# A change to a kernel

A Trainium2 kernel in raw Bass. Each change is traced through the code before it is run; then its result is given, and at the end why.

## The inputs

From the reference program:

~~~python
D_MODEL = 2048
BATCH = 1
SEQ = 256
DEPTH = 1
HEAD_DIM = 64
Q_CHUNK = 128
A_CONFIGS = ((128, 1), (512, 4), (2048, 16))
N_A_GROUPS = len(A_CONFIGS)
A_HEADS_PER_GROUP = 4
A_HEADS = N_A_GROUPS * A_HEADS_PER_GROUP
A_BLOCK = 128
B_HEADS = 8
MOBA_BLOCK = 256
MOBA_TOPK = 3
C_KV_HEADS = 3
C_GROUP = 4
C_HEADS = C_KV_HEADS * C_GROUP
CMP_STRIDE = 16
CMP_LEN = 2 * CMP_STRIDE
CMP_HIDDEN = 128
SLC_BLOCK = 64
SLC_TOPN = 16
WIN = 512
FORCE_SCORE = 1e9
N_HEADS = A_HEADS + B_HEADS + C_HEADS
MIX_WIDTH = N_HEADS * HEAD_DIM
A_WIDTH = 3 * A_HEADS * HEAD_DIM
B_WIDTH = 3 * B_HEADS * HEAD_DIM
C_Q_WIDTH = C_HEADS * HEAD_DIM
C_KV_WIDTH = 6 * C_KV_HEADS * HEAD_DIM
C_GATE_WIDTH = 3 * C_HEADS
IN_WIDTH = A_WIDTH + B_WIDTH + C_Q_WIDTH + C_KV_WIDTH + C_GATE_WIDTH
D_FF = 5632
CONV_WIDTH = 3
N_BUCKETS = 32
T5_MAX_DIST = 2048
EPS = 1e-6
NEG = -1e30
Q_SCALE = HEAD_DIM ** -0.5
PLE_DIM = 256
RMS_EPS = 1e-6
N_HEADS_2 = 16
QK_NOPE_DIM = 128
QK_ROPE_DIM = 64
Q_BLOCK = 128
def setup_inputs(seed=0):
    out = dict(first_inputs(seed))
    for name, value in second_inputs(seed + 1).items():
        if name != "x":
            out[name + "_2"] = value
    return out
def setup_inputs(seed=0):
    import zlib
    import numpy as np
    out = dict(_drawn_inputs(seed))
    spreads = {}
    factors = {'b_gate_2': 8.0,
     'q_norm_2': 4.885,
     'kv_norm_2': 3.661,
     'b_rg_a_2': 64.0,
     'b_rg_x_2': 63.598,
     'ple_norm_2': 25.015,
     'conv_b_2': 5.594,
     'ffn_norm_2': 2.708}
    for name, (base, spread) in spreads.items():
        noise = np.random.default_rng([zlib.crc32(name.encode()), seed]).standard_normal(out[name].shape)
        drawn = base * np.exp(spread * noise) if base else spread * noise
        out[name] = __import__('jax').numpy.asarray(drawn.astype(out[name].dtype))
    for name, factor in factors.items():
        out[name] = (out[name] * factor).astype(out[name].dtype)
    return out
~~~

## The kernel

This version passes the check below. Parts that the changes do not touch are left out, as marked.

~~~python
import concourse.bass as bass
from concourse import mybir
from contextlib import ExitStack
S = 256
# ... lines 5 to 11 stand in the diff
VEC = [("norm_attn", 16), ("norm_mlp", 16), ("norm_final", 16), ("attn_norm_2", 16), ("q_norm_2", 6),
       ("kv_norm_2", 4), ("ffn_norm_2", 16), ("ple_norm_2", 16), ("final_norm_2", 16), ("conv_w", 264),
# ... lines 14 to 16 left out
def offsets(table):
    at, out = 0, {}
# ... lines 19 to 26 left out
        self.sem, self.n, self.at = sem, 0, at
    def up(self, key=None, by=1):
        self.n += by
        if key is not None:
            self.at[key] = (self.sem, self.n)
        return self.sem, by
    def now(self):
        return self.sem, self.n
class Waits:
    def __init__(self, eng):
        self.eng, self.seen = eng, {}
    def wait_ge(self, sem, value):
        if value > self.seen.get(id(sem), 0):
            self.seen[id(sem)] = value
            self.eng.wait_ge(sem, value)
class Quiet:
    def then_inc(self, sem, by):
        return self
# ... lines 45 to 50 left out
class Slot:
    def __init__(self, ap, mark=None):
        self.ap, self.mark, self.free = ap, mark, []
class Ring:
    def __init__(self, slots):
        self.slots, self.i = slots, 0
    def next(self):
        s = self.slots[self.i % len(self.slots)]
        self.i += 1
        return s
def program(nc, D, out):
    fp32, f32r = mybir.dt.float32, mybir.dt.float32r
    u32, i32 = mybir.dt.uint32, mybir.dt.int32
    ALU, ACT, AX = mybir.AluOpType, mybir.ActivationFunctionType, mybir.AxisListType.X
    base = ExitStack()
    def keep(name, cols, dt=fp32):
        return base.enter_context(nc.sbuf_tensor(name, [128, cols], dt))
    def tiles(ap):
        return ap.rearrange("p (k t) -> p k t", t=S)
    XT = tiles(keep("XT", 16 * S)[:, :])
    hcat = keep("hcat", 32 * S, f32r)[:, :].rearrange("p (k c t) -> p k c t", c=2, t=S)
    H = hcat[:, :, 0, :], hcat[:, :, 1, :]
    raw_sb = keep("raw", NRAW * COLS)
    sph, spl = keep("sph", NSPL * COLS, f32r), keep("spl", NSPL * COLS, f32r)
    vec, cst, ones, nrm, sqs = (
        keep("vec", NVEC), keep("cst", NCST), keep("ones", 128), keep("nrm", 2 * S), keep("sqs", 2 * S))
    banks = [base.enter_context(nc.psum_tensor(f"ps{i}", [128, 512], fp32)) for i in range(8)]
    at = {}
    def mark(name):
        return Mark(base.enter_context(nc.semaphore(name)), at)
    P, A, V, G = mark("pe_done"), mark("act_done"), mark("dve_done"), mark("pool_done")
    x_in = [mark(f"x_in{c}") for c in range(4)]
    cst_in, vec_in, small_in, toe_out = mark("cst_in"), mark("vec_in"), mark("small_in"), mark("toe_out")
# ... lines 84 to 93 stand in the diff
    PP, PS, PT, PO = Ring(bank[0:2]), Ring(bank[2:4]), Ring(bank[4:6]), Ring(bank[6:8])
    SQ = Ring([Slot(sqs[:, i * S:(i + 1) * S]) for i in range(2)])
# ... lines 96 to 101 left out
    def cc(name):
        a, b = COFF[name]
        return cst[:, a:b]
    names, lins = [0], {}
# ... lines 106 to 108 left out
    def allocator(stack):
        def alloc(cols, dt=fp32):
            return stack.enter_context(nc.sbuf_tensor(f"t_{new()}", [128, cols], dt))[:, :]
        return alloc
    steps, pieces = [], []
    def step(*s):
        steps.append(s)
# ... lines 116 to 118 left out
        for _ in gen:
            pass
    def piece(src, cut=1, view=None, after=()):
        n, parts = src.free_size(), src.shape[0]
        pieces.append({"src": src, "view": view or (lambda ap: ap[0:parts, 0:n]), "after": list(after),
                       "cut": cut, "n": n})
        return len(pieces) - 1
    flip = [0]
    def turn():
        flip[0] ^= 1
        return "A" if flip[0] else "V"
    def linT(srcs, x, xk, kind, n=0, ks=None, made=None, **more):
        s = PP.next()
        L = {"id": new(), "form": "T", "kind": kind, "n": n, "x": x, "xk": xk, "o": [s.ap[:, 0:S]],
             "before": [list(s.free)], "parts": [], **more}
        lins[L["id"]] = L
        kt = sum(w.free_size() // 128 for w in srcs)
        L["ks"], k = list(ks or range(kt)), 0
        for q, src in enumerate(srcs):
            p, nk = piece(src), src.free_size() // 128
            L["parts"].append((p, k, nk))
            k += nk
            L["kt"] = kt
            step("take", p)
            step("lin", L, q, 0)
            step("give", p)
            if k == kt:
                L["end"] = [("used", p)]
                L["xt"] = xt[n] if kind in ("res", "pg") else None
                step("evac", L, 0)
                s.free = [("fr" if kind in ("fy2", "pg", "cmpkv") else "ev", L["id"], 0)]
                if made:
                    made(0, ("ev", L["id"], 0))
            yield
    def linN(srcs, x, xk, cols, kind, n=0, pool=(), made=None, **more):
        two = [PP.next(), PP.next()]
        L = {"id": new(), "form": "N", "kind": kind, "n": n, "x": x, "xk": xk, "cols": cols,
             "o": [s.ap[:, 0:cols] for s in two], "before": [list(s.free) for s in two], "parts": [], **more}
        lins[L["id"]] = L
        kt = sum(w.free_size() // cols for w in srcs)
        L["kt"], k = kt, 0
        for q, src in enumerate(srcs):
            p, nk = piece(src, 2 if q in pool else 1), src.free_size() // cols
            L["parts"].append((p, k, nk))
            step("take", p)
            for i in range(2):
                step("lin", L, q, i)
                if k + nk == kt:
                    L["end"] = [("mm", L["id"]), ("used", p)]
                    step("evac", L, i)
                    two[i].free = [("ev", L["id"], i)]
                    if made:
                        made(i, ("ev", L["id"], i))
            step("give", p)
            k += nk
            yield
    def halved(w, n):
        h = w.shape[2] // 2
        return [w[n, :, 0:h], w[n, :, h:2 * h]]
    def squares(src, nkt, ring=None):
        s = PS.next()
        return {"id": new(), "src": src, "nkt": nkt, "k": 0, "slot": s, "before": list(s.free), "ring": ring or SQ}
    def sq(Q, key):
        b = Q["ring"].next()
        step("sq", Q, Q["k"], key, b.ap, list(b.free))
        b.free = [("sqm", Q["id"], Q["k"])]
        Q["k"] += 1
    def rmsnorm(src, gain, nkt, keys, NT, pair=None, dst=None, first=0, sums=None, then=None):
        Q = sums or squares(src, nkt, NT)
# ... lines 188 to 192 left out
        made, late = [], []
# ... lines 194 to 217 left out
        def made(i, key):
            xt[n] = key
# ... lines 220 to 222 left out
    xt = [("x", c // 4) for c in range(16)]
    st = ExitStack()
    al = allocator(st)
# ... lines 226 to 232 left out
    SB = Ring([Slot(al(S)) for _ in range(7)])
    PB = Ring([Slot(al(S)) for _ in range(3)])
    NT = Ring(PB.slots + SB.slots[0:2])
# ... lines 236 to 255 left out
        s.free = [("toe_sb", v)]
    tb = [None] * 24
    def make_bias(head, slot, after=()):
# ... lines 259 to 270 left out
    def to_q(n, slot, after=()):
        def made(_, key):
            tq[slot] = key
        return linT(halved(D["w_in"], n), H, ht, "q", n, made=made, slot=slot, after=list(after))
    def to_k(w, n, slot, after=()):
        def made(_, key):
            tk[slot] = key
        return linT(halved(w, n), H, ht, "k", n, made=made, slot=slot, after=list(after))
    def to_v(n, at_, after=()):
        def made(i, key):
            tv[at_, i] = tv[at_ + 128, i] = key
# ... lines 282 to 296 left out
        s.free = [("hid", br)]
        hid_free[:] = [("cw2", br)]
        o.free = [("cmp", br)]
# ... lines 300 to 329 left out
        s.free = [("pct", i)]
# ... lines 331 to 354 left out
        now = [None]
# ... lines 356 to 384 left out
        parts = []
# ... lines 386 to 399 left out
            for n, tile in enumerate(job["tiles"]):
# ... lines 401 to 447 left out
        step("halves", ("os", tile), H, tile, oT[:, tile, :], [ot[tile]] + h_free)
# ... lines 449 to 463 left out
    sums = squares(XT, 16)
# ... lines 465 to 471 left out
    al = allocator(st)
    share(5, 2, 1)
    FF = []
    for _ in range(2):
        f = al(16 * S, f32r).rearrange("p (k c t) -> p k c t", c=2, t=S)
        FF.append(Slot((f[:, :, 0, :], f[:, :, 1, :])))
# ... lines 478 to 483 stand in the diff
        for m in (n, 44 + n):
            b = CA.next()
            go(linT(halved(D["w_up"], m), H, h2, "up", m, made=lambda i, key, b=b: got.append((b, key)),
                    buf=b.ap, bfree=list(b.free)))
        (a_buf, a_key), (g_buf, g_key) = got
        step("glu", n, a_buf.ap, g_buf.ap, a_key, g_key)
# ... lines 490 to 495 stand in the diff
        for n in range(16):
            go(residual([D["w_down"][n, :, c * COLS:c * COLS + m * 128]], f.ap, keys, n))
# ... lines 498 to 500 left out
        f.free = [("P", f"down{c}")]
    before = None
    for c in range(6):
        f, keys = FF.next(), []
# ... lines 505 to 511 left out
        before = (c, f, keys)
    sums = squares(XT, 16)
    down(*before, sums)
    again = squares(XT, 16, NT)
    xt = rmsnorm(XT, "norm_final", 16, xt, NT, dst=XT, sums=sums, then=again)
# ... lines 517 to 519 left out
    al = allocator(st)
# ... lines 521 to 524 left out
    al = allocator(st2)
# ... lines 526 to 530 left out
    SB = Ring([Slot(al(S)) for _ in range(4)])
    PB = Ring([Slot(al(S)) for _ in range(3)])
# ... lines 533 to 535 left out
        b.free = [(e, "block2") for e in "PAVG"]
    RS = Ring([Slot([al(S) for _ in range(4)]) for i in range(2)])
    RO = Ring([Slot(al(S)) for _ in range(2)])
    NT = Ring([Slot(Y[:, i, :]) for i in range(10, 16)])
# ... lines 540 to 543 left out
        def made(_, key):
            lt[k] = key
# ... lines 546 to 575 left out
        rw.free = [("rg", j)]
        s.free = [("rec_r", j)]
        yt[j] = ("y", j)
        sr.free = [yt[j]]
# ... lines 580 to 586 left out
    to = [None] * 16
# ... lines 588 to 591 left out
        keys, after = [], list(hb.free)
        def made(i, key):
            keys.append(key)
# ... lines 595 to 638 left out
    al = allocator(st2)
# ... lines 640 to 654 left out
        g.free = [gk[1]]
# ... lines 656 to 666 left out
        g.free = [gk[1]]
        step("halves", ("ms", n), OQ, n, M[:, n, :], [gk[1], ("P", "oq")])
        tms.append(("ms", n))
    sums = squares(XT, 16)
    for n in range(16):
        go(residual(halved(D["w_out_2"], n), OQ, tms, n))
        if n:
            sq(sums, xt[n - 1])
    step("fence", "peer")
# ... lines 676 to 695 stand in the diff
    til = al(32).bitcast(u32).rearrange("p (c k) -> p c k", c=2)
# ... lines 697 to 706 stand in the diff
    def to_pq(n):
        def made(_, key):
# ... lines 709 to 729 stand in the diff
        step("score", n, s.ap, list(s.free), tpq[2 * h:2 * h + 2], b.ap, list(b.free))
        s.free = [("sc", n)]
# ... lines 732 to 736 left out
        b.free = [("top", tag)]
        yield 2 * n
    def select(n):
        b = SC.slots[0]
        for c in range(2):
            yield from top16((n, c), tvl[:, c, :], til[:, c, :], b.ap[:, c * 128:(c + 1) * 128], 128, ("sc", n))
        b.free = [("top", (n, 1))]
        step("cand", n)
        yield from top16((n, 2), bv, bc, cand.rearrange("p a b -> p (a b)"), 256, ("cand", n))
        step("split_c", n)
        for c in range(2):
            step("pick_i", n, c)
# ... lines 749 to 771 stand in the diff
                while spent * count < total * n:
                    cost = next(side, None)
                    if cost is None:
                        break
                    spent += cost
# ... lines 777 to 864 stand in the diff
        g = GB.next()
# ... lines 866 to 868 left out
        g.free = [xt[n]]
# ... lines 870 to 877 left out
        made = []
# ... lines 879 to 924 left out
    def done(key):
        return at.get(key, (None, 0)) if counting[0] or key is None else at[key]
# ... lines 927 to 930 left out
    def sync_program(e, q):
# ... lines 932 to 940 left out
        for s in steps:
# ... lines 942 to 948 left out
            elif k == "toe":
                a, b = TOE[s[1]]
                q.wait_ge(*done(("toe_sb", s[1])))
                e.dma_start(D["toe"][a:b, :], toe[0:b - a, s[1], :]).then_inc(*toe_out.up(("toe", s[1]), 16))
            elif k == "load_rw":
# ... lines 954 to 956 left out
                e.dma_start(ap, D["w_rg"][j]).then_inc(*rw_in[m].up(("rw", j), 16))
            elif k == "load_sk":
# ... lines 959 to 971 stand in the diff
                _, c, key = s
                q.wait_ge(*done(key))
                e.dma_start(out[512 * c:512 * c + 512, :].rearrange("(k p) t -> p k t", p=128),
                            fin[:, 4 * c:4 * c + 4, :]).then_inc(*out_done.up(("out", c), 16))
        q.wait_ge(*done(("out", 3)))
    def tensor_program(e, q):
        for s in steps:
            k = s[0]
            if k == "lin":
                _, L, part, i = s
# ... lines 982 to 1104 left out
            elif k == "back":
# ... lines 1106 to 1108 left out
                for n, u in enumerate(job["parts"]):
# ... lines 1110 to 1118 left out
                    for b in range(i + 1):
                        ins = e.matmul(u["out"], lhsT=u["v"][b], rhs=u["pb"].ap[:, b * 128:(b + 1) * 128],
                                       start=br is None and b == 0, stop=br != 0 and b == i)
                    ins.then_inc(*P.up(("o", job["id"], n)))
            elif k == "rec":
# ... lines 1124 to 1127 left out
                    q.wait_ge(*done(x))
# ... lines 1129 to 1143 stand in the diff
                q.wait_ge(*done(("sk",)))
                for x in before:
                    q.wait_ge(*done(x))
                for c in range(2):
                    m = 2 * h + c
                    q.wait_ge(*done(keys[c]))
                    ins = e.matmul(ap[:, c * 128:(c + 1) * 128], lhsT=pq[:, m, i * 128:(i + 1) * 128],
                                   rhs=sk[:, m * 128:(m + 1) * 128], start=True, stop=True)
                ins.then_inc(*P.up(("score", n)))
            elif k == "embed":
                _, c, j, p, ap, before = s
                a = spl_ap[pieces[p]["spl"]]
                q.wait_ge(*done(("lo", p)))
                for x in before:
                    q.wait_ge(*done(x))
                for n in range(2):
# ... lines 1160 to 1173 stand in the diff
                    q.wait_ge(*done((x, s[1])))
    def scalar_program(e, q):
        def evac(L, i):
            kind, n, o, ev = L["kind"], L["n"], L["o"][i], ("ev", L["id"], i)
            if kind == "q":
                q.wait_ge(*done(L["end"][i]))
                for x in L["after"]:
                    q.wait_ge(*done(x))
                e.activation(qT[:, L["slot"], :], o, ACT.Copy, scale=0.125).then_inc(*A.up(ev))
            elif kind == "v" and L["eng"][i] == "A":
                q.wait_ge(*done(L["end"][i]))
# ... lines 1185 to 1229 left out
            elif kind == "yr":
# ... lines 1231 to 1235 left out
                e.activation(Y[:, n, :], Y[:, n, :], ACT.Tanh, scale=0.7978845608028654).then_inc(*A.up(("yr3", n)))
            elif kind == "sig":
                q.wait_ge(*done(L["end"][i]))
                q.wait_ge(*done(("vec",)))
# ... lines 1240 to 1245 stand in the diff
                    q.wait_ge(*done(x))
                e.activation(L["g"], o, ACT.Sigmoid).then_inc(*A.up(("fr", L["id"], 0)))
        for s in steps:
# ... lines 1249 to 1344 left out
            elif k == "mla_o" and s[4] == "A":
                _, h, ap, key, eng, after = s
                q.wait_ge(*done(key))
# ... lines 1348 to 1363 stand in the diff
                for x in before:
                    q.wait_ge(*done(x))
                e.activation(b, ap[:, 0:256], ACT.Copy).then_inc(*A.up(("sc", n)))
            elif k == "expert":
                n = s[1]
                i, h = heads_order[n]
# ... lines 1370 to 1381 stand in the diff
                e.activation(emb[:, 4 * c + j, :], ap[:, 0:S], ACT.Copy).then_inc(*A.up(("emb", 4 * c + j)))
            mark_here(A, "A", s)
            if k == "fence":
                for x in "PVG":
                    q.wait_ge(*done((x, s[1])))
    def vector_program(e, q):
        def window(what, src):
            kind, kv = what // 3, what % 3
            v = src.rearrange("p (n r) -> p r n", r=16)
            for a in range(2):
                pe = peT[0:64, kind, 16 * a:16 * a + 16].unsqueeze(2).to_broadcast([64, 16, 15])
                ins = e.tensor_tensor(tpe[0:64, 16 * a:16 * a + 16, kv, :], v[:, :, a:a + 15], pe, ALU.add)
                ins.then_inc(*V.up(("win", what)))
        def evac(L, i):
            kind, n, o, ev = L["kind"], L["n"], L["o"][i], ("ev", L["id"], i)
# ... lines 1397 to 1405 left out
                e.tensor_copy(vN[:, i, L["at"]:L["at"] + 256], o).then_inc(*V.up(ev))
# ... lines 1407 to 1431 left out
                e.tensor_copy(L["dst"], o).then_inc(*V.up(ev))
# ... lines 1433 to 1436 left out
                e.tensor_copy(L["dst"][:, i, :], o).then_inc(*V.up(ev))
# ... lines 1438 to 1442 left out
                e.tensor_tensor(L["dst"], o, cc("cos"), ALU.mult).then_inc(*V.up())
                e.tensor_tensor(L["sw"], L["sw"], cc("sin"), ALU.mult).then_inc(*V.up())
                q.wait_ge(*V.now())
                e.tensor_tensor(L["dst"], L["dst"], L["sw"], ALU.add).then_inc(*V.up(ev))
# ... lines 1447 to 1483 left out
        for s in steps:
# ... lines 1485 to 1514 left out
                e.tensor_tensor(N["pair"][1][:, n, :], o, N["pair"][0][:, n, :].bitcast(fp32), ALU.subtract
                                ).then_inc(*V.up(("nl", N["id"], n)))
# ... lines 1517 to 1622 left out
                        e.tensor_scalar(b, b, c[:, 7:8], job["gate"], ALU.mult, ALU.mult
                                        ).then_inc(*V.up(("p", id_, n)))
# ... lines 1625 to 1732 left out
            elif k == "pick_i":
# ... lines 1734 to 1742 left out
                e.tensor_reduce(e1[:, 16 * c:16 * c + 16], oh[c], AX, ALU.add).then_inc(*V.up(("e1", n, c)))
            elif k == "expert":
                n = s[1]
                i, h = heads_order[n]
                hs = slice(16 * h, 16 * h + 16)
                g = gat[:, i, hs]
                q.wait_ge(*done(("e1", n, 1)))
# ... lines 1750 to 1757 stand in the diff
                q.wait_ge(*done(("ge", n)))
# ... lines 1759 to 1803 stand in the diff
                    q.wait_ge(*done((x, s[1])))
    def gpsimd_program(e, q):
        for s in steps:
            k = s[0]
            if k == "split" and pieces[s[1]]["cut"] == 2:
                p = pieces[s[1]]
                h, l = spl_ap[p["spl"]]
# ... lines 1811 to 1843 stand in the diff
                    q.wait_ge(*done((x, s[1])))
    programs = (sync_program, tensor_program, scalar_program, vector_program, gpsimd_program)
    for fn in programs:
# ... lines 1847 to 1854 stand in the diff
        block = base.enter_context(nc.Block())
# ... lines 1856 to 1870 left out
def constants():
# ... lines 1872 to 1875 left out
    ident = np.eye(128, dtype=f)
    mask = np.where(np.arange(256)[None, :] <= 128 + p[:, None], 0.0, NEG).astype(f)
    half = 32
# ... lines 1879 to 1883 left out
    end = np.arange(15) * 16 + 31
# ... lines 1885 to 1891 stand in the diff
    large = 16 + (np.log(nf / f(16)) / f(math.log(2048 / 16)) * f(16)).astype(np.int32)
# ... lines 1893 to 1899 left out
def layout(inp):
    import numpy as np
    g = {k: np.asarray(v) for k, v in inp.items()}
    def tiles(w, c=128):
        k, n = w.shape
        return np.ascontiguousarray(w.reshape(k // 128, 128, n // c, c).transpose(2, 1, 0, 3)).reshape(
            n // c, 128, (k // 128) * c)
# ... lines 1907 to 1932 left out
    at = 0
    for name, n in (("w_cq", 768), ("w_ckv", 512), ("w_kr", 64), ("w_xr", 2048),
                       ("w_yr", 2048), ("w_ga", 2048), ("w_gr", 2048)):
        part = w[:, at:at + n]
# ... lines 1937 to 1945 left out
    for name in ("w_attn_o", "w_rnn_o", "w_out", "w_peer_q", "w_ple_gate", "w_ple_proj"):
        d[name + ("_2" if name == "w_out" else "")] = tiles(g[name + "_2"][0])
    d["w_ple_proj"] = np.ascontiguousarray(
# ... lines 1949 to 1958 stand in the diff
    import numpy as np
    import concourse.bacc as bacc
    from concourse.bass_utils import run_bass_kernel_spmd as run
    nc = bacc.Bacc("TRN2", target_bir_lowering=False, num_devices=1)
# ... lines 1963 to 1970 stand in the diff
    r = run(nc, [arrays], core_ids=[0])
    return np.ascontiguousarray(r.results[0]["out_0"].T)[None]
~~~

## The check

Each version is built for the chip and then run in the instruction-level simulator with its race detector on. The run must end, and the outputs must be finite and agree with the reference within bounds. A version can fail by a data race, a semaphore race, a deadlock, NaN or inf, wrong values, a read of memory that it has not written, or a refusal by the build. The simulator fills memory that was never written with NaN and refuses most reads of bytes that still belong to an earlier tile.

## Change 1, to the kernel above

~~~diff
--- before.py
+++ after.py
@@ -5,7 +5,6 @@
 NRAW = 5
 NSPL = 4
 COLS = 1024
-UD = 1536
 NEG = -1e30
 LOW = -3.0e38
 THREE = ((0, 0), (0, 1), (1, 0))
@@ -84,10 +83,10 @@
     raw_in = [mark(f"raw_in{i}") for i in range(NRAW)]
     rw_in = [mark(f"rw_in{i}") for i in range(2)]
     sk_in, pp_in, out_done = mark("sk_in"), mark("pp_in"), mark("out_done")
-    dense_out = [mark(f"dense_out{i}") for i in range(2)]
-    rows_in = [mark(f"rows_in{i}") for i in range(16)]
-    vrow_in = [mark(f"vrow_in{i}") for i in range(5)]
-    pick_in = [mark(f"pick_in{i}") for i in range(6)]
+    zero_out = mark("zero_out")
+    park_out = [mark(f"park_out{i}") for i in range(2)]
+    gate_out = [mark(f"gate_out{i}") for i in range(2)]
+    gated_in_ = [mark(f"gated_in{i}") for i in range(3)]
     raw_ap = [raw_sb[:, i * COLS:(i + 1) * COLS] for i in range(NRAW)]
     spl_ap = [(sph[:, i * COLS:(i + 1) * COLS], spl[:, i * COLS:(i + 1) * COLS]) for i in range(NSPL)]
     bank = [Slot(b[:, :]) for b in banks]
@@ -478,6 +477,8 @@
     FF = Ring(FF)
     CA = Ring([Slot(al(S)) for _ in range(6)])
     NT = Ring([Slot(al(S)) for _ in range(5)])
+    zero = al(1024)
+    step("zero", zero)
     h2 = rmsnorm(XT, "norm_mlp", 16, xt, NT, pair=H, sums=sums)
     def up(n, f, k, keys, before):
         got = []
@@ -490,6 +491,8 @@
         g_buf.free = [("glu", n)]
         step("halves", ("ff", n), f.ap, k, a_buf.ap, [("glu", n)] + before)
         a_buf.free = [("ff", n)]
+        if n < 32:
+            step("clear", n, zero, ("ff", n))
         keys.append(("ff", n))
     def down(c, f, keys, sums=None):
         m = len(keys)
@@ -676,20 +679,24 @@
     st2.close()
     st.close()
     outer, st = ExitStack(), ExitStack()
-    emb = tiles(allocator(outer)(16 * S))
+    ppq = allocator(outer)(4 * S, f32r).rearrange("p (k c t) -> p k c t", c=2, t=S)
+    PQ = ppq[:, :, 0, :], ppq[:, :, 1, :]
     al = allocator(st)
     share(4, 1, 3)
-    sk = al(2048)
-    UT = 2048 - UD
-    xn = al(2 * UT).rearrange("p (i c) -> p i c", i=2)
-    acc = al(2048)
-    pqs = al(16 * S)
-    pq = tiles(pqs)
-    eidx, epos = (al(256).bitcast(i32).rearrange("p (i k) -> p i k", i=2) for _ in range(2))
-    gat, actv, elem = (al(256).rearrange("p (i k) -> p i k", i=2) for _ in range(3))
+    work = al(6144)
+    sk, pq = work[:, 0:2048], tiles(work[:, 2048:6144])
+    acc = al(4096).rearrange("p (i c) -> p i c", i=2)
+    epos = al(256).bitcast(i32).rearrange("p (i k) -> p i k", i=2)
+    gat = al(256).rearrange("p (i k) -> p i k", i=2)
     SC = Ring([Slot(al(256))])
     s2 = Ring([Slot(al(256)) for _ in range(2)])
-    ST = Ring([Slot(al(512), i) for i in range(2)])
+    ST = Ring([Slot(al(1024).rearrange("p (g t) -> p g t", t=S), i) for i in range(2)])
+    CB = Ring([Slot(al(S)) for _ in range(3)])
+    CQ = []
+    for _ in range(4):
+        f = al(2 * S, f32r).rearrange("p (c t) -> p c t", c=2)
+        CQ.append(Slot((f[:, 0, :], f[:, 1, :])))
+    CQ = Ring(CQ)
     cand = al(256).rearrange("p (a b) -> p a b", a=16)
     oh = [al(256).rearrange("p (a b) -> p a b", a=16) for _ in range(2)]
     tvl, tfl = (al(32).rearrange("p (c k) -> p c k", c=2) for _ in range(2))
@@ -697,10 +704,9 @@
     bv, bf, e1 = al(16), al(32), al(32)
     bc, bd = al(16).bitcast(u32), al(32).bitcast(u32)
     hsm = al(8)
-    n5 = tiles(al(UT // 128 * S))
-    big = [al(2048) for _ in range(3)]
+    ppT = [al(S) for _ in range(2)]
     NT = Ring([Slot(pq[:, i, :]) for i in range(5)])
-    t_n5 = rmsnorm(XT, "ffn_norm_2", 16, xt, NT, pair=H, dst=n5, first=UD // 128, sums=sums)
+    t_n5 = rmsnorm(XT, "ffn_norm_2", 16, xt, NT, pair=H, sums=sums)
     step("load_sk")
     step("mark", "pq")
     tpq = [None] * 16
@@ -709,21 +715,17 @@
             tpq[n] = key
         return linT(halved(D["w_peer_q"], n), H, t_n5, "copy", n, made=made, dst=pq[:, n, :],
                     after=[("P", "pq"), ("V", "pq")], eng="A")
-    stored = {}
-    def dense(c):
-        def made(i, key):
-            b = ST.next()
-            step("store", c, i, key, lins[key[1]], b.ap, b.mark, list(b.free))
-            b.free = [("dense", c, i)]
-            stored[b.mark] = ("dense", c, i)
-        return linN([D["u_dense"][c, :, j:j + COLS] for j in range(0, 4 * UD, COLS)], H, t_n5, 512, "none", c,
-                    (2,), made=made)
-    def natural(i):
-        s = PT.next()
-        step("natural", i, s.ap, list(s.free), t_n5[UD // 128:])
-        s.free = [("xn", i)]
-    heads_order = [(i, h) for i in range(2) for h in range(8)]
-    tpart = {}
+    now = [None]
+    def scores_of(e):
+        if e % 4 == 0:
+            now[0] = ST.next()
+        b = now[0]
+        def made(_, key):
+            if e % 4 == 3:
+                step("park", e // 4, b.ap, b.mark, key)
+                b.free = [("park", e // 4)]
+        return linT(halved(D["u_dense"], e), H, t_n5, "gelu", e, made=made, dst=b.ap[:, e % 4, :], after=list(b.free))
+    heads_order = [(i, h) for h in range(8) for i in range(2)]
     def score(n):
         i, h = heads_order[n]
         s, b = PS.next(), SC.next()
@@ -749,23 +751,15 @@
             yield 768
         step("expert", n)
         yield 768
-    per = 2048 // UT
-    rows_u = Ring([Slot(b[:, j * UT:(j + 1) * UT], n * per + j) for n, b in enumerate(big + [acc]) for j in range(per)])
-    slot_of = {}
-    def experts_in(n):
-        for k in range(16):
-            if 0 <= n < 16:
-                s = slot_of[n, k]
-                step("dot", n, k, s.ap)
-                s.free = [("dot", n, k)]
-            if 0 <= n + 1 < 16:
-                s = slot_of[n + 1, k] = rows_u.next()
-                step("urow", n + 1, k, s.ap, s.mark, list(s.free))
-            yield UT if n >= 0 else 0
-    def together(main, side):
+        step("scatter", n)
+    def heads_in():
+        for n in range(16):
+            score(n)
+            yield from select(n)
+    def together(main, side, share_of):
         spent, n = 0, 0
-        total = 256 * UT + 16 * (5 * 512 + 3 * 768)
-        count = sum(m[1] for m in main)
+        total = 16 * (5 * 512 + 3 * 768)
+        count = share_of * sum(m[1] for m in main)
         for gen, _ in main:
             for _ in gen:
                 n += 1
@@ -777,88 +771,65 @@
         go(side)
     go(to_pq(0))
     go(to_pq(1))
-    for i in range(2):
-        natural(i)
-    def heads_in():
-        for n in range(18):
-            if n < 16:
-                score(n)
-            if n:
-                yield from experts_in(n - 2)
-            if n < 16:
-                yield from select(n)
-    main = [(to_pq(n), 2) for n in (2, 3)]
-    for n in range(7):
-        main += [(to_pq(2 * n + j), 2) for j in (4, 5) if n < 6] + [(dense(n), UD // 256)]
-    main += [(dense(n), UD // 256) for n in range(7, 32)]
-    together(main, heads_in())
-    written = list(stored.values())
-    rows_v = Ring([Slot(b, j) for j, b in enumerate([pqs[:, 0:2048], pqs[:, 2048:4096]] + big)])
-    for n, b in enumerate(rows_v.slots):
-        b.free = [("score", 15)] if n < 2 else [("dot", 15, 15)]
-    vslot = {}
-    def pick(n, k):
-        step("pick", n, k, 2 + k // 4 if n == 0 else n % 2, written)
-    def fetch(g):
-        if g < 256:
-            s = vslot[g] = rows_v.next()
-            step("vrow", g, s.ap, s.mark, list(s.free))
-    def experts_out(n):
-        parts = 1 if n else 4
-        w = 16 // parts
-        for k in range(16):
-            if k % w == 0:
-                step("coef", n, k, w)
-            s = vslot[16 * n + k]
-            step("axpy", n, k, s.ap, k // w * w, merged)
-            s.free = [("axpy", n, k)]
-            fetch(16 * n + k + len(rows_v.slots))
-            if n < 15 and k < 8:
-                pick(n + 1, 2 * k)
-                pick(n + 1, 2 * k + 1)
-    ppT = [o.rearrange("p a b -> p (a b)") for o in oh]
-    step("mark", "n5")
-    def embedding():
-        step("load_pp")
-        for k in range(2):
-            step("halves", ("pp", k), H, k, ppT[k], [("pp_in",), ("P", "n5")])
-        for c in range(4):
-            p = piece(D["w_ple_proj"][c])
+    together([(to_pq(n), 2) for n in range(2, 16)] + [(scores_of(e), 2) for e in range(128)], heads_in(), 0.6)
+    step("load_pp")
+    for k in range(2):
+        step("halves", ("pp", k), PQ, k, ppT[k], [("pp_in",)])
+    GA = Ring([Slot([work[:, 2048 * i + 1024 * j:2048 * i + 1024 * j + 1024].rearrange("p (g t) -> p g t", t=S)
+                     for j in range(2)], i) for i in range(3)])
+    for b in GA.slots:
+        b.free = [("score", 15)]
+    group = {}
+    def gated_in(g):
+        if g < 32:
+            b = group[g] = GA.next()
+            step("gated_in", g, b.ap, b.mark, list(b.free))
+    gated_in(0)
+    gated_in(1)
+    before = [list(s.free) for s in bank]
+    step("mark", "u_done")
+    for e in range(128):
+        if e % 4 == 0:
+            gated_in(e // 4 + 2)
+        b, t, c = group[e // 4], CB.next(), CQ.next()
+        step("gated", e, [x[:, e % 4, :] for x in b.ap], t.ap, list(t.free), c.ap, list(c.free))
+        b.free = [("gm", e)]
+        t.free = [("c", e)]
+        for half in range(2):
+            p = piece(D["peer_v"][128 * e:128 * e + 128, COLS * half:COLS * half + COLS])
             step("take", p)
-            for j in range(4):
-                s = PP.next()
-                step("embed", c, j, p, s.ap, list(s.free))
-                s.free = [("emb", 4 * c + j)]
+            step("values", e, half, p, c.ap, before if e == 0 else [])
             step("give", p)
-    def merge(i):
-        sums = squares(XT, 16) if i else None
-        for c in range(16):
-            s = PT.next()
-            step("merge", i, c, s.ap, list(s.free), xt[c])
-            xt[c] = ("merge", i, c)
-            s.free = [xt[c]]
-            if i and c:
-                sq(sums, xt[c - 1])
-        return sums
-    merged = [("dot", 15, 15)]
-    for k in range(len(rows_v.slots)):
-        fetch(k)
-    for k in range(16):
-        pick(0, k)
-    for n in range(16):
-        experts_out(n)
-        if n == 0:
-            embedding()
-        if n % 8 == 7:
-            sums = merge(n // 8)
-            merged = [("tr", n // 8, 15)]
+        c.free = [("used", p)]
+    for half in range(2):
+        for i in range(2):
+            for cb in (2 * half, 2 * half + 1):
+                step("summed", i, cb, bank[4 * i + cb].ap, turn(), p - 1 + half)
+                bank[4 * i + cb].free = [("sum", i, cb)]
+    sums = squares(XT, 16)
+    for c in range(16):
+        s = PT.next()
+        step("merge", c, s.ap, list(s.free), xt[c])
+        xt[c] = ("merge", c)
+        s.free = [xt[c]]
+        if c:
+            sq(sums, xt[c - 1])
     fence()
     st.close()
     st = ExitStack()
     al = allocator(st)
+    emb = tiles(al(16 * S))
     GB = Ring([Slot(al(S)) for _ in range(3)])
     NT = Ring([Slot(al(S)) for _ in range(6)])
     fin = tiles(al(16 * S))
+    for c in range(4):
+        p = piece(D["w_ple_proj"][c])
+        step("take", p)
+        for j in range(4):
+            s = PP.next()
+            step("embed", c, j, p, s.ap, list(s.free))
+            s.free = [("emb", 4 * c + j)]
+        step("give", p)
     n6 = rmsnorm(XT, "ple_norm_2", 16, xt, NT, pair=H, sums=sums)
     sums = squares(XT, 16)
     for n in range(16):
@@ -959,13 +930,14 @@
                 for x in "PAVG":
                     q.wait_ge(*done((x, "peer")))
                 e.dma_start(sk, D["subkeys"]).then_inc(*sk_in.up(("sk",), 16))
-            elif k == "store":
-                _, c, i, key, L, ap, m, before = s
+            elif k == "park":
+                _, g, ap, m, key = s
                 q.wait_ge(*done(key))
-                e.dma_start(D["dense"][i * 128:(i + 1) * 128, 512 * c:512 * c + 512], ap
-                            ).then_inc(*dense_out[m].up(("dense", c, i), 16))
+                e.dma_start(D["park"][512 * g:512 * g + 512].rearrange("(g p) t -> p g t", p=128), ap
+                            ).then_inc(*park_out[m].up(("park", g), 16))
             elif k == "load_pp":
-                q.wait_ge(*done(("gate", 15)))
+                for x in "PAVG":
+                    q.wait_ge(*done((x, "peer")))
                 e.dma_start(ppT[0], D["pT"][0:128]).then_inc(*pp_in.up(None, 16))
                 e.dma_start(ppT[1], D["pT"][128:256]).then_inc(*pp_in.up(("pp_in",), 16))
             elif k == "result":
@@ -1129,15 +1101,6 @@
                 e.matmul(ap[:, 0:S], lhsT=rw[:, 0:128], rhs=xc, start=True, stop=True)
                 e.matmul(ap[:, S:2 * S], lhsT=rw[:, 128:256], rhs=xc, start=True, stop=True
                          ).then_inc(*P.up(("rg", j)))
-            elif k == "natural":
-                _, i, ap, before, keys = s
-                q.wait_ge(*done(("cst",)))
-                for x in before:
-                    q.wait_ge(*done(x))
-                for n in range(UT // 128):
-                    q.wait_ge(*done(keys[n]))
-                    ins = e.transpose(ap[:, n * 128:(n + 1) * 128], n5[:, n, i * 128:(i + 1) * 128], cc("ident"))
-                ins.then_inc(*P.up(("nat", i)))
             elif k == "score":
                 _, n, ap, before, keys, _, _ = s
                 i, h = heads_order[n]
@@ -1160,14 +1123,31 @@
                     q.wait_ge(*done(("pp", n)))
                     for x, y in THREE:
                         ins = e.matmul(ap[:, 0:S], lhsT=a[x][:, j * 256 + n * 128:j * 256 + n * 128 + 128],
-                                       rhs=H[y][:, n, :], start=n + x + y == 0, stop=n == 1 and x == 1)
+                                       rhs=PQ[y][:, n, :], start=n + x + y == 0, stop=n == 1 and x == 1)
                 ins.then_inc(*P.up(("used", p) if j == 3 else ("emb_mm", 4 * c + j)))
+            elif k == "values":
+                _, n, half, p, c, before = s
+                v = spl_ap[pieces[p]["spl"]]
+                q.wait_ge(*done(("cl", n)))
+                q.wait_ge(*done(("lo", p)))
+                for bank_free in before:
+                    for x in bank_free:
+                        q.wait_ge(*done(x))
+                for i in range(2):
+                    for cb in range(2):
+                        for x, y in THREE:
+                            ins = e.matmul(bank[4 * i + 2 * half + cb].ap, lhsT=c[x][:, i * 128:(i + 1) * 128],
+                                           rhs=v[y][:, 512 * cb:512 * cb + 512], start=n + x + y == 0,
+                                           stop=n == 127 and x == 1)
+                ins.then_inc(*P.up(("used", p)))
             elif k == "merge":
-                _, i, c, ap, before, _ = s
-                q.wait_ge(*done(("axpy", 8 * i + 7, 15)))
+                _, c, ap, before, _ = s
                 for x in before:
                     q.wait_ge(*done(x))
-                e.transpose(ap[:, 0:128], acc[:, c * 128:(c + 1) * 128], cc("ident")).then_inc(*P.up(("tr", i, c)))
+                for i in range(2):
+                    q.wait_ge(*done(("sum", i, c // 4)))
+                    ins = e.transpose(ap[:, i * 128:(i + 1) * 128], acc[:, i, c * 128:(c + 1) * 128], cc("ident"))
+                ins.then_inc(*P.up(("tr", c)))
             mark_here(P, "P", s)
             if k == "fence":
                 for x in "AVG":
@@ -1240,6 +1220,11 @@
                 for x in L["gfree"]:
                     q.wait_ge(*done(x))
                 e.activation(L["g"], o, ACT.Sigmoid, bias=vcol("b_gate_2", L["col"])).then_inc(*A.up(ev))
+            elif kind == "gelu":
+                q.wait_ge(*done(L["end"][i]))
+                for x in L["after"]:
+                    q.wait_ge(*done(x))
+                e.activation(L["dst"], o, ACT.Gelu_apprx_tanh).then_inc(*A.up(ev))
             elif kind == "pg":
                 q.wait_ge(*done(L["end"][i]))
                 for x in L["gfree"]:
@@ -1348,16 +1333,16 @@
                 for x in after:
                     q.wait_ge(*done(x))
                 e.activation(o2[:, h, :], ap[:, 0:S], ACT.Copy).then_inc(*A.up(("mla_o", h)))
-            elif k == "store":
-                _, c, i, key, L, ap, m, before = s
-                q.wait_ge(*done(L["end"][i]))
+            elif k == "gated":
+                _, n, _, t, _, o, before = s
+                q.wait_ge(*done(("c", n, 0)))
                 for x in before:
                     q.wait_ge(*done(x))
-                e.activation(ap, L["o"][i], ACT.Copy).then_inc(*A.up(key))
-            elif k == "natural":
-                i, ap = s[1], s[2]
-                q.wait_ge(*done(("nat", i)))
-                e.activation(xn[:, i, :], ap[:, 0:UT], ACT.Copy).then_inc(*A.up(("xn", i)))
+                e.activation(o[0], t, ACT.Copy).then_inc(*A.up(("ch", n)))
+            elif k == "summed" and s[4] == "A":
+                _, i, cb, ap, eng, p = s
+                q.wait_ge(*done(("used", p)))
+                e.activation(acc[:, i, 512 * cb:512 * cb + 512], ap, ACT.Copy).then_inc(*A.up(("sum", i, cb)))
             elif k == "score":
                 _, n, ap, _, _, b, before = s
                 q.wait_ge(*done(("score", n)))
@@ -1370,12 +1355,6 @@
                 g = gat[:, i, 16 * h:16 * h + 16]
                 q.wait_ge(*done(("gx", n)))
                 e.activation(g, g, ACT.Exp, accum_out=hsm[:, 0:1]).then_inc(*A.up(("ge", n)))
-            elif k == "coef":
-                _, n, c, w = s
-                i, h = heads_order[n]
-                a = actv[:, i, 16 * h + c:16 * h + c + w]
-                q.wait_ge(*done(("ca", n, c)))
-                e.activation(a, a, ACT.Gelu_apprx_tanh).then_inc(*A.up(("cg", n, c)))
             elif k == "embed":
                 _, c, j, p, ap, before = s
                 q.wait_ge(*done(("used", p) if j == 3 else ("emb_mm", 4 * c + j)))
@@ -1750,8 +1729,7 @@
                 e.scalar_tensor_tensor(out=e1[:, 0:16], in0=e1[:, 0:16], scalar=128.0, in1=e1[:, 16:32], op0=ALU.mult,
                                        op1=ALU.add).then_inc(*V.up())
                 q.wait_ge(*V.now())
-                e.tensor_copy(eidx[:, i, hs], e1[:, 0:16]).then_inc(*V.up(("ei", n)))
-                e.tensor_scalar(e1[:, 16:32], e1[:, 0:16], cc("row")[:, i:i + 1], None, ALU.add).then_inc(*V.up())
+                e.tensor_scalar(e1[:, 16:32], e1[:, 0:16], 256.0, cc("row")[:, i:i + 1], ALU.mult, ALU.add).then_inc(*V.up())
                 q.wait_ge(*V.now())
                 e.tensor_copy(epos[:, i, hs], e1[:, 16:32]).then_inc(*V.up(("ep", n)))
                 e.tensor_scalar(g, bv, bv[:, 0:1], None, ALU.subtract).then_inc(*V.up(("gx", n)))
@@ -1759,45 +1737,25 @@
                 e.reciprocal(hsm[:, 0:1], hsm[:, 0:1]).then_inc(*V.up())
                 q.wait_ge(*V.now())
                 e.tensor_scalar(g, g, hsm[:, 0:1], None, ALU.mult).then_inc(*V.up(("gate", n)))
-            elif k == "dot":
-                _, n, c, ap = s
-                i, h = heads_order[n]
-                q.wait_ge(*done(("urow", n, c)))
-                q.wait_ge(*done(("xn", i)))
-                e.tensor_tensor_reduce(out=ap, in0=ap, in1=xn[:, i, :], scale=1.0, scalar=0.0, op0=ALU.mult,
-                                       op1=ALU.add, accum_out=actv[:, i, 16 * h + c:16 * h + c + 1]
-                                       ).then_inc(*V.up(("dot", n, c)))
-            elif k == "coef":
-                _, n, c, w = s
-                i, h = heads_order[n]
-                hs = slice(16 * h + c, 16 * h + c + w)
-                a = actv[:, i, hs]
-                q.wait_ge(*done(("pick", n, c + w - 1)))
-                q.wait_ge(*done(("dot", n, 15)))
-                e.tensor_tensor(a, a, elem[:, i, hs], ALU.add).then_inc(*V.up(("ca", n, c)))
-                q.wait_ge(*done(("cg", n, c)))
-                q.wait_ge(*done(("gate", n)))
-                e.tensor_tensor(a, a, gat[:, i, hs], ALU.mult).then_inc(*V.up(("co", n, c)))
-            elif k == "axpy":
-                _, n, j, ap, part, before = s
-                i, h = heads_order[n]
-                c = actv[:, i, 16 * h + j:16 * h + j + 1]
-                q.wait_ge(*done(("co", n, part)))
-                q.wait_ge(*done(("vrow", 16 * n + j)))
-                if h == 0 and j == 0:
-                    for x in before:
-                        q.wait_ge(*done(x))
-                    e.tensor_scalar(acc, ap, c, None, ALU.mult).then_inc(*V.up(("axpy", n, j)))
-                else:
-                    q.wait_ge(*done(("axpy", n, j - 1) if j else ("axpy", n - 1, 15)))
-                    e.scalar_tensor_tensor(out=acc, in0=ap, scalar=c, in1=acc, op0=ALU.mult, op1=ALU.add
-                                           ).then_inc(*V.up(("axpy", n, j)))
+            elif k == "gated":
+                _, n, (a, g), t, before, o, _ = s
+                q.wait_ge(*done(("gated_in", n // 4)))
+                for x in before:
+                    q.wait_ge(*done(x))
+                e.tensor_tensor(t, a, g, ALU.mult).then_inc(*V.up(("c", n, 0)))
+                at["gm", n] = V.now()
+                q.wait_ge(*done(("ch", n)))
+                e.tensor_tensor(o[1], t, o[0].bitcast(fp32), ALU.subtract).then_inc(*V.up(("cl", n)))
+                at["c", n] = V.now()
+            elif k == "summed" and s[4] == "V":
+                _, i, cb, ap, eng, p = s
+                q.wait_ge(*done(("used", p)))
+                e.tensor_copy(acc[:, i, 512 * cb:512 * cb + 512], ap).then_inc(*V.up(("sum", i, cb)))
             elif k == "merge":
-                _, i, c, ap, before, key = s
-                x = XT[:, c, i * 128:(i + 1) * 128]
-                q.wait_ge(*done(("tr", i, c)))
+                _, c, ap, before, key = s
+                q.wait_ge(*done(("tr", c)))
                 q.wait_ge(*done(key))
-                e.tensor_tensor(x, ap[:, 0:128], x, ALU.add).then_inc(*V.up(("merge", i, c)))
+                e.tensor_tensor(XT[:, c, :], ap[:, 0:S], XT[:, c, :], ALU.add).then_inc(*V.up(("merge", c)))
             mark_here(V, "V", s)
             if k == "fence":
                 for x in "PAG":
@@ -1811,33 +1769,37 @@
                 q.wait_ge(*done(("hi", s[1])))
                 e.tensor_tensor(l[:, 0:p["n"]], raw_ap[p["raw"]][:, 0:p["n"]], h[:, 0:p["n"]].bitcast(fp32),
                                 ALU.subtract).then_inc(*G.up(("lo", s[1])))
-            elif k == "urow":
-                _, n, c, ap, m, before = s
-                i, h = heads_order[n]
-                q.wait_ge(*done(("ei", n)))
-                for x in before:
-                    q.wait_ge(*done(x))
-                e.indirect_dma_start(out=ap, out_offset=None, in_=D["u_rest"], in_offset=bass.IndirectOffsetOnAxis(
-                    ap=eidx[:, i, 16 * h + c:16 * h + c + 1], axis=0)).then_inc(*rows_in[m].up(("urow", n, c), 16))
-            elif k == "vrow":
-                _, g, ap, m, before = s
-                n, c = g // 16, g % 16
-                i, h = heads_order[n]
-                q.wait_ge(*done(("ei", n)))
-                for x in before:
-                    q.wait_ge(*done(x))
-                e.indirect_dma_start(out=ap, out_offset=None, in_=D["peer_v"], in_offset=bass.IndirectOffsetOnAxis(
-                    ap=eidx[:, i, 16 * h + c:16 * h + c + 1], axis=0)).then_inc(*vrow_in[m].up(("vrow", g), 16))
-            elif k == "pick":
-                _, n, c, m, keys = s
+            elif k == "zero":
+                e.memset(s[1], 0.0).then_inc(*G.up(("zero",)))
+            elif k == "clear":
+                _, n, ap, key = s
+                q.wait_ge(*done(("zero",)))
+                q.wait_ge(*done(key))
+                e.dma_start(D["gates"].rearrange("(p e) t -> p (e t)", p=128)[:, 1024 * n:1024 * n + 1024], ap
+                            ).then_inc(*zero_out.up(("clear", n), 16))
+            elif k == "scatter":
+                n = s[1]
                 i, h = heads_order[n]
                 q.wait_ge(*done(("ep", n)))
-                for x in keys:
-                    q.wait_ge(*done(x))
-                e.indirect_dma_start(out=elem[:, i, 16 * h + c:16 * h + c + 1], out_offset=None, in_=D["dense_flat"],
-                                     in_offset=bass.IndirectOffsetOnAxis(
-                                         ap=epos[:, i, 16 * h + c:16 * h + c + 1], axis=0)
-                                     ).then_inc(*pick_in[m].up(("pick", n, c), 16))
+                q.wait_ge(*done(("gate", n)))
+                q.wait_ge(*done(("clear", 31)))
+                if h:
+                    q.wait_ge(*done(("scatter", n - 2)))
+                for c in range(16 * h, 16 * h + 16):
+                    e.indirect_dma_start(out=D["gates_flat"], out_offset=bass.IndirectOffsetOnAxis(
+                        ap=epos[:, i, c:c + 1], axis=0), in_=gat[:, i, c:c + 1], in_offset=None, compute_op=ALU.add
+                        ).then_inc(*gate_out[i].up(("scatter", n), 16))
+            elif k == "gated_in":
+                _, g, (a, w), m, before = s
+                for x in before:
+                    q.wait_ge(*done(x))
+                q.wait_ge(*done(("scatter", 14)))
+                q.wait_ge(*done(("scatter", 15)))
+                q.wait_ge(*done(("park", g)))
+                e.dma_start(a, D["park"][512 * g:512 * g + 512].rearrange("(g p) t -> p g t", p=128)
+                            ).then_inc(*gated_in_[m].up(None, 16))
+                e.dma_start(w, D["gates"][512 * g:512 * g + 512].rearrange("(g p) t -> p g t", p=128)
+                            ).then_inc(*gated_in_[m].up(("gated_in", g), 16))
             mark_here(G, "G", s)
             if k == "fence":
                 for x in "PAV":
@@ -1847,8 +1809,8 @@
         quiet = Quiet()
         fn(quiet, Waits(quiet))
     counting[0] = False
-    every = [P, A, V, G, *x_in, cst_in, vec_in, small_in, toe_out, *raw_in, *rw_in, sk_in, pp_in, out_done, *dense_out,
-             *rows_in, *vrow_in, *pick_in]
+    every = [P, A, V, G, *x_in, cst_in, vec_in, small_in, toe_out, *raw_in, *rw_in, sk_in, pp_in, out_done, zero_out,
+             *park_out, *gate_out, *gated_in_]
     for m in every:
         m.n = 0
     with base:
@@ -1885,7 +1847,7 @@
     ok = np.stack([(end[None, :] <= (128 * i + p)[:, None]) for i in range(2)], 1).reshape(128, 30)
     iota = np.broadcast_to(np.arange(16, dtype=f), (128, 16))
     cst = np.concatenate([ident, ident[:, ::-1], mask, cos4, sin4, ok.astype(f), np.where(ok, 0.0, NEG).astype(f), iota,
-                          np.stack([p * 16384, (p + 128) * 16384], 1).astype(f)], 1)
+                          np.stack([p, p + 128], 1).astype(f)], 1)
     dist = 255 - np.arange(384)
     n = np.maximum(dist, 0)
     nf = np.maximum(n, 1).astype(f)
@@ -1949,10 +1911,7 @@
         d["w_ple_proj"].reshape(4, 4, 128, 256).transpose(0, 2, 1, 3)).reshape(4, 128, 1024)
     d["subkeys"] = np.ascontiguousarray(
         g["peer_subkeys_2"][0].reshape(16, 128, 128).transpose(2, 0, 1)).reshape(128, 2048)
-    u = g["peer_u_2"][0]
-    d["u_dense"] = np.ascontiguousarray(
-        u[:, :UD].reshape(32, 512, UD // 128, 128).transpose(0, 3, 2, 1)).reshape(32, 128, 4 * UD)
-    d["u_rest"] = np.ascontiguousarray(u[:, UD:])
+    d["u_dense"] = tiles(g["peer_u_2"][0].T)
     d["peer_v"] = g["peer_v_2"][0]
     return d
 def kernel(**inputs):
@@ -1963,8 +1922,9 @@
     arrays = {f"in_{k}": np.ascontiguousarray(v) for k, v in layout(inputs).items()}
     D = {k[3:]: nc.dram_tensor(k, v.shape, mybir.dt.from_np(v.dtype), kind="ExternalInput").ap()
          for k, v in arrays.items()}
-    D["dense"] = nc.dram_tensor("dense_scratch", (256, 16384), mybir.dt.float32).ap()
-    D["dense_flat"] = D["dense"].rearrange("t (e o) -> (t e) o", o=1)
+    D["park"] = nc.dram_tensor("park_scratch", (16384, S), mybir.dt.float32).ap()
+    D["gates"] = nc.dram_tensor("gates_scratch", (16384, S), mybir.dt.float32).ap()
+    D["gates_flat"] = D["gates"].rearrange("e (t o) -> (e t) o", o=1)
     D["toe"] = nc.dram_tensor("toe_scratch", (32, 384), mybir.dt.float32).ap()
     out = nc.dram_tensor("out_0", (2048, S), mybir.dt.float32, kind="ExternalOutput").ap()
     program(nc, D, out)
~~~

### Trace

1. The hunks, in order.
 - `UD` goes.
 - Semaphores `dense_out`, `rows_in`, `vrow_in`, `pick_in` give way to `zero_out`, two `park_out`, two `gate_out`, three `gated_in_`.
 - The feed-forward phase gains `zero = al(1024)`, a `zero` step and 32 `clear` DMAs into `D["gates"]`.
 - The peer phase gains `ppq`, `work` (holding `sk` and `pq`), a wider `acc`, four-tile `ST` slots, `CB`, `CQ` and `ppT`; `emb` moves later.
 - `dense` and `natural` become `scores_of`, with kind `gelu` and step `park`. `heads_order` becomes head-major.
 - Row fetches, `dot`, `axpy` and `pick` become `scatter`, `gated_in`, `gated`, `values`, `summed` and one `merge` per tile.
 - The engine programs, constants, layout and DRAM scratch follow.

2. Space in the peer phase. Old large buffers in KiB: emb 16, sk 8, xn 4, acc 8, pqs 16, ST 4, n5 4, big 24, indices 5; together 89. New: ppq 4, work 24, acc 16, ST 8, CB 3, CQ 8, ppT 2, epos and gat 2; together 67. The phase shrinks. The feed-forward phase grows by 4 KiB, but its total cannot be formed from the printed lines.

3. Pacing of `together`. Could `score(n)` capture `None` from `tpq`? `total` = 16*4864 = 77824 and `count` = 0.6*(28+256) = 170.4, so each main trip releases about 457 units. If a head costs the 4864 that the total assumes, head n starts near trip 10.7n. `score(2)` comes near trip 21 and needs `to_pq(3)`, made by trip 4. `score(14)` comes near trip 149 and needs `to_pq(15)`, made by trip 28. Head 0 has `go(to_pq(0))` and `go(to_pq(1))` in front. This closes.

4. Scatter. Position is expert*256 + token, below 2^22, exact in fp32. Within one head the 16 experts of a token are distinct. Across heads an expert may repeat, which needs ordering, since the Trainium skill warns that overlapping accumulates lose additions. `q.wait_ge(*done(("scatter", n - 2)))` waits for all 16 DMAs of the previous head with the same i, as the key ends at its last increment. The other i has other tokens. `compute_op` is issued from GpSimd, as an accumulate must be. `clear` 31 stands at 32*16 = 512 on `zero_out`, the full count, so no partial count satisfies it.

5. `scores_of`, the writer of `ST`. It has no `yield`, so it is a plain function. The call `[(scores_of(e), 2) for e in range(128)]` runs all 128 bodies before `together` starts. Each body runs `now[0] = ST.next()` for e%4 == 0 and evaluates the argument `after=list(b.free)`. Question: what does `b.free` hold then? The assignment `b.free = [("park", e // 4)]` is inside `made`, which runs only when the `linT` generator reaches its last source. No generator has been advanced yet, and a fresh `Slot` has `free = []`. Every one of the 128 `after` lists is therefore empty.

6. Running it with numbers. e=0..3 write slot 0; `park` 0 is stepped after e=3 and reads slot 0. e=4..7 write slot 1, then `park` 1. e=8 belongs to group 2, slot 0 again. The ACT code is `for x in L["after"]: q.wait_ge(*done(x))` over an empty list, then `e.activation(L["dst"], o, ACT.Gelu_apprx_tanh)` into slot 0. Its other wait is `L["end"]`, the matmul. e=124 does the same to slot 1.

7. Does another chain order `park` 0 before that write? The DMA increments `park_out[0]`. The only printed wait for a `park` key is in Pool's `gated_in`, stepped after all 128 scores. The matmul of e=8 depends on weight pieces, possibly loaded by SP after `park` 0 was issued. The Trainium skill's DMA page says completion is not FIFO per issuing engine and that only the completion semaphore gives the order, so a later load's completion does not cover the park's read. The SBUF read of `park` 0 and the ACT write of e=8 are unordered. This is a data race, on every group from 2 to 31.

8. The same missing wait may affect semaphores. `park` 0 and `park` 2 both increment `park_out[0]` with no wait on the key of `park` 0 between them, while `gated_in(0)` waits for 16. Increments of park 2 could meet it, unless they are ordered after those of park 0. It follows from step 5 but comes later: park 2 waits for the gelu of e=11, after the racing write of e=8.

9. `zero` and the clears. The clears read `zero` from SBUF by DMA. After the feed-forward phase its space is open to reuse, and the next wait on `clear` is in `scatter`, in the peer phase. The visible fence waits cover `mark_here` marks of P, A, V and G, not shown to include DMA completion. A second unordered overwrite is possible, but the release and the next allocations are in left-out lines. It would also be a data race.

10. `gated_in`. Slots cover `work` columns 0:2048, 2048:4096 and 4096:6144, that is `sk` and `pq`. The frees are `("score", 15)`, the last reader of both on TensorE. Later trips wait for `("gm", e)`, overwritten up to the group's last e, and the slot comes round after three groups. Two DMAs add 32 and the wait is on the full sum. This closes.

11. `gated` and `values`. `t` is written by VectorE, read by ACT (`ch`), then by VectorE (`cl`); `("c", n)` is recorded after `cl`. `c` is freed by the second half's `("used", p)`. The eight banks hold one group each: i, half and cb give 4i+2half+cb. Start occurs only for n=0, x=y=0, and stop at n=127. Bank frees are awaited at e=0. `summed` waits for `("used", p - 1 + half)`, the right last piece for each half. `merge` waits for both `sum` keys.

12. `pp`: `ppT` is loaded behind the `peer` marks, split into `PQ`, and `embed` reads `PQ` behind `("pp", n)`. Fine.

13. Weighing. The lost `park` wait is certain from the printed lines, independent of schedule, and precedes the semaphore fault it may cause. The possible overwrite of `zero` would be the same kind and earlier. The forecast is an unordered access to memory. The remaining doubt is whether the detector credits same-queue DMA order.

Verdict before the run: it fails with a data race (chance of passing: 8 in 100).

### Result

The version failed with a data race.

~~~text
RaceCondition: Single-core race (core 0)
WRITE(t_380) without proper synchronization with prior op READ(t_189) that updates zero_out to 512, but this WRITE only waited on zero_out >= 0. The prior op is SDMA packets on SWDGE queue 0 (qPoolDynamic) engines 0,1,2,3,4,5,6,7,8,9,10,11,12,13,14,15 (#31 on engine 0).
Prior Instruction I-45837 :  PL DMACopy wait:S[dve_done]>=1137 out=[dt.float32@gates_scratch_set+31744:[[32768, 128], [1, 1024]]] in=[dt.float32@t_189_set:[[1024, 128], [1, 1024]]] queue=qPoolDynamic mode=Copy oob_is_err=True cce_op=AluOpType.bypass single_packet=False ant_dge_precooked=False  update:S[zero_out]+=16
Current Instruction I-41311 : DVE TensorTensor wait:S[act_done]>=967 out=[dt.float32r@t_380_set+2816:[[5120, 128], [1, 256]]] in=[dt.float32@t_379_set+3328:[[4096, 128], [1, 256]], dt.float32@t_380_set+2560:[[5120, 128], [1, 256]]] op=AluOpType.subtract  update:S[dve_done]++1
~~~

## Trying a fix

Step 9 names it: the prior read is clear 31 of `zero` (offset 31744, `zero_out` 512); the VectorE write of t_380 awaits none of it. Pool's fence mark must follow completion. Steps 5 to 8 name a second slip, the empty `after` lists, mended too by a lazy `scores_of`.

~~~diff
--- before.py
+++ after.py
@@ -518,4 +518,5 @@
     again = squares(XT, 16, NT)
     xt = rmsnorm(XT, "norm_final", 16, xt, NT, dst=XT, sums=sums, then=again)
+    step("cleared", zero[:, 0:1])
     step("fence", "block2")
     st.close()
@@ -725,5 +726,6 @@
                 step("park", e // 4, b.ap, b.mark, key)
                 b.free = [("park", e // 4)]
-        return linT(halved(D["u_dense"], e), H, t_n5, "gelu", e, made=made, dst=b.ap[:, e % 4, :], after=list(b.free))
+        yield from linT(halved(D["u_dense"], e), H, t_n5, "gelu", e, made=made, dst=b.ap[:, e % 4, :],
+                        after=list(b.free))
     heads_order = [(i, h) for h in range(8) for i in range(2)]
     def score(n):
@@ -1772,4 +1774,7 @@
             elif k == "zero":
                 e.memset(s[1], 0.0).then_inc(*G.up(("zero",)))
+            elif k == "cleared":
+                q.wait_ge(*done(("clear", 31)))
+                e.memset(s[1], 0.0).then_inc(*G.up(("cleared",)))
             elif k == "clear":
                 _, n, ap, key = s
~~~

Pool waits for all 512 of `zero_out`, then a memset raises `pool_done`, so a fence on Pool's mark likely covers every clear. `scores_of` now reads `b.free` only when its turn comes, so the gelu of group g waits for park g-2. No space is added. The phase-end fence stands in left-out lines, and the unordered scatters of the two token halves, which the first race hid, may be refused. Chance of passing: 70 in 100.

The patched version passed the check.

The run confirms the `cleared` repair in the simulator; the version was not run on a chip. It cures the race by an ordering, and gives up the clears' overlap with block 2. "Pool's fence mark must follow completion" is too strong: direct waits before the reusing writes would do. The try is wrong that the phase-end fence stands in left-out lines: the patch's own context prints `step("fence", "block2")` before `st.close()`. What is left out is the body of `mark_here`, and the pass bears out that Pool's mark follows the memset. The `scores_of` hunk was not tested alone and, for the bytes of the `ST` slots, likely adds unneeded order.

## Why change 1 failed

By the Trainium skill's DMA page, only the full completion count tells a waiting engine that a DMA is done. A fence over engine marks does not show that unless a marked engine knew it before its mark, as by a wait for the count. Before the change no `zero` buffer and no clears existed here. On a chip the write is equally unordered, and a late read would put nonzero values into `gates`; much work lies between, and whether harm would occur is not run.

The trace in hindsight. The verdict was right, but mainly by a wrong cause; step 9 named the real one, only as "possible", because the release stood in left-out lines. Step 7 is false where it says "a later load's completion does not cover the park's read". Within one ring a later packet's write comes after an earlier packet's read, so a load on the park's rings, issued after `park` 0, covers it once its full count has arrived. That issue order is in left-out lines, so likely. Step 8 likely falls too: by the DMA page a load's increment lands only after every earlier write of that SDMA engine, and the increments of `park` 0 are such writes. The increments of `park` 2 are safe if they are ordered after those of `park` 0 or after the wait in `gated_in(0)`. The printed lines do not settle whether they were before the patch. Step 13's "certain from the printed lines" is false, since left-out lines decide whether the race exists. Step 5's empty lists are correct. The patched version fills them, so its pass does not show whether they alone would race.

To carry over. When a DMA is added that reads an SBUF buffer in a scoped allocation, check that the first writes into the reused space are ordered after the DMA's read, as by a wait for its full completion count at the scope's end or before those writes; a fence over the engines' marks did not include it here until an engine waited for it before its mark.
